# A change to a kernel

A Trainium2 kernel in Tile. Each change is traced through the code before it is run; then its result is given, and at the end why.

## The inputs

From the reference program:

~~~python
D_MODEL = 1024
BATCH = 1
SEQ = 2048
DEPTH = 2
N_MIXERS = 2
N_GLA = (DEPTH + 1) // N_MIXERS
N_RWKV = DEPTH // N_MIXERS
GLA_HEADS = 4
GLA_KEY_WIDTH = D_MODEL // 2
GLA_VAL_WIDTH = D_MODEL
GLA_DK = GLA_KEY_WIDTH // GLA_HEADS
GLA_DV = GLA_VAL_WIDTH // GLA_HEADS
GLA_GATE_RANK = 16
GLA_GATE_NORMALIZER = 16.0
GLA_CHUNK = 64
GLA_IN = 2 * GLA_KEY_WIDTH + 2 * GLA_VAL_WIDTH + GLA_GATE_RANK
RWKV_HEAD = 64
RWKV_WIDTH = D_MODEL
RWKV_HEADS = RWKV_WIDTH // RWKV_HEAD
RWKV_DECAY_RANK = 64
RWKV_ICLR_RANK = 64
RWKV_IN = 4 * RWKV_WIDTH + RWKV_DECAY_RANK + RWKV_ICLR_RANK
RMS_EPS = 1e-6
GN_EPS = 64e-5
kernel_name = "hybrid_gla_rwkv7_interleaved"
_first_inputs = setup_inputs
_narrow_inputs = setup_inputs
~~~

The reference program's inputs, by name, type and shape:

~~~text
x: float32 [1, 2048, 1024]
gla_pre_norm: float32 [1, 1024]
gla_w_in: float32 [1, 1024, 3088]
gla_w_alpha_up: float32 [1, 16, 512]
gla_b_alpha: float32 [1, 512]
gla_head_norm: float32 [1, 256]
gla_w_out: float32 [1, 1024, 1024]
gla_post_norm: float32 [1, 1024]
rwkv_pre_norm: float32 [1, 1024]
rwkv_w_in: float32 [1, 1024, 4224]
rwkv_mu: float32 [1, 4224]
rwkv_w0: float32 [1, 1024]
rwkv_w_decay_up: float32 [1, 64, 1024]
rwkv_a0: float32 [1, 1024]
rwkv_w_iclr_up: float32 [1, 64, 1024]
rwkv_k_k: float32 [1, 1024]
rwkv_k_a: float32 [1, 1024]
rwkv_r_k: float32 [1, 16, 64]
rwkv_ln_w: float32 [1, 1024]
rwkv_ln_b: float32 [1, 1024]
rwkv_w_out: float32 [1, 1024, 1024]
rwkv_post_norm: float32 [1, 1024]
~~~

## The kernel

This version passes the check below. Parts that the changes do not touch are left out, as marked.

~~~python
import math
from contextlib import ExitStack
import concourse.bass as bass
import concourse.tile as tile
from concourse import mybir
from concourse._compat import with_exitstack
F32 = mybir.dt.float32
F32R = mybir.dt.float32r
AF = mybir.ActivationFunctionType
ALU = mybir.AluOpType
PSUM = bass.MemoryType.PSUM
DRAM = bass.MemoryType.DRAM
P = 128
T = 2048
D = 1024
NK = D // P
HALF = 1024
NH = T // HALF
TB = 512
NTB = HALF // TB
C = 64
NC_ = TB // C
GH, GDK, GDV = 4, 128, 256
SC = 128
NS = TB // SC
NHP = 8
RMS_EPS = 1e-6
GN_EPS = 64e-5
KAPPA = math.exp(-0.5)
_INS = ["x", "gla_pre_norm", "gla_w_in", "gla_w_alpha_up", "gla_b_alpha", "gla_head_norm", "gla_w_out",
        "gla_post_norm", "rwkv_pre_norm", "rwkv_w_in", "rwkv_mu", "rwkv_w0", "rwkv_w_decay_up", "rwkv_a0",
        "rwkv_w_iclr_up", "rwkv_k_k", "rwkv_k_a", "rwkv_r_k", "rwkv_ln_w", "rwkv_ln_b", "rwkv_w_out",
        "rwkv_post_norm"]
_OUTS = [((1, T, D), "float32")]
class Trunk:
    def __init__(self, ctx, tc, ins, out):
        self.tc, self.nc, self.i, self.out = tc, tc.nc, ins, out
        self.sb = ctx.enter_context(tc.tile_pool(name="sb", bufs=1))
        self.pp = ctx.enter_context(tc.tile_pool(name="pp", bufs=1, space=PSUM))
        self.dr = ctx.enter_context(tc.tile_pool(name="dr", bufs=1, space=DRAM))
        self.n = 0
        self.last = {}
    BUFS = dict(R=4, ws=1, wh=2, wl=2, A=5, ra=3, ve=5, BK=5, bk=1, kx=3, rx=3, vx=2, sg=2, bv=2, ts=2, s=1, ce=1,
                a=1, kkx=1, sq=1, y=1, y2=1, AD=1, L=1, Tl=1, TD=1, TT=1, pp=1, wt=1, T=1, wa=1, up=2, st=4, cs=4, s1=8)
    PB = dict(pj=2, tp=2, x=1, ch=2, y=1)
    def t(self, tag, *shape, dt=F32):
        self.n += 1
        return self.sb.tile([P, *shape], dt, tag=tag, name=f"{tag}_{self.n}", bufs=self.BUFS[tag])
    def const(self, name, shape, dt=F32):
        return self.sb.tile(shape, dt, tag=name, name=name, bufs=1)
    def ps(self, tag, shape):
        self.n += 1
        return self.pp.tile(shape, F32, tag=tag, name=f"ps_{tag}_{self.n}", bufs=self.PB[tag])
    def mm(self, out, lhsT, rhs, start=True, stop=True):
        return self.nc.tensor.matmul(out, lhsT, rhs, start=start, stop=stop)
    def order(self, key, ins):
        prev = self.last.get(key)
        if prev is not None:
            self.tc.add_manual_dep(ins.ins, prev.ins.name,
                                   mybir.DependencyInfo(mybir.DependencyClass.NoSync, mybir.DependencyReason.DATA),
                                   reason="accumulation groups of one bank")
        self.last[key] = ins
    def mm3(self, out, lh, ll, rh, rl, nk, lsel, rsel, key=None, first=True, last=True):
        n = 3 * nk
        j = 0
        for k in range(nk):
            for a, b in ((lh, rh), (lh, rl), (ll, rh)):
                ins = self.mm(out, lsel(a, k), rsel(b, k), start=first and j == 0, stop=last and j == n - 1)
                if key is not None:
                    self.order(key, ins)
                j += 1
    def split(self, src, hi, lo):
        g = self.nc.gpsimd
        g.tensor_scalar(hi, src, 1.0, 0.0, op0=ALU.mult, op1=ALU.add)
        g.tensor_sub(lo, src, hi.bitcast(F32))
    def wblock(self, src, a, b):
        nc = self.nc
        w = a * b
        hi = self.t("wh", 1024, dt=F32R)
        lo = self.t("wl", 1024, dt=F32R)
        st = self.t("ws", 1024)[:, :w]
        nc.sync.dma_start(st.rearrange("p (k c) -> p k c", k=a), src.rearrange("(k p) c -> p k c", p=P))
        self.split(st, hi[:, :w], lo[:, :w])
        return (hi[:, :w].rearrange("p (k c) -> p k c", k=a), lo[:, :w].rearrange("p (k c) -> p k c", k=a))
    def setup(self):
        nc, i = self.nc, self.i
        g = nc.gpsimd
        nc.scalar.preload_act_table_set("natural_log_exp_and_others")
        ident = self.ident = self.const("ident", [P, P])
        g.memset(ident, 0.0)
        g.affine_select(out=ident, in_=ident, compare_op=ALU.not_equal, fill=1.0, base=0, pattern=[[-1, P]],
                        channel_multiplier=1)
        mk = self.mask = self.const("mask", [P, P])
        g.memset(mk, 1.0)
        for h in (0, 64):
            g.affine_select(out=mk[h:h + 64, 0:64], in_=mk[h:h + 64, 0:64], compare_op=ALU.is_gt, fill=0.0, base=0,
                            pattern=[[1, 64]], channel_multiplier=-1)
            g.affine_select(out=mk[h:h + 64, 64:128], in_=mk[h:h + 64, 64:128], compare_op=ALU.is_ge, fill=0.0,
                            base=0, pattern=[[1, 64]], channel_multiplier=-1)
        gm = self.gmask = self.t("AD", P)
# ... lines 101 to 117 left out
        X = mybir.AxisListType.X
# ... lines 119 to 128 left out
        rows = self.t("L", 1024)
# ... lines 130 to 157 left out
        self.x1 = [self.dr.tile([HALF, D], F32, tag=f"x1_{h}", name=f"x1_{h}", bufs=1) for h in range(NH)]
        self.h2 = [self.dr.tile([HALF, D], F32, tag=f"h2_{h}", name=f"h2_{h}", bufs=1) for h in range(NH)]
        self.ys = [[self.dr.tile([D, HALF], F32, tag=f"ys_{l}_{h}", name=f"ys_{l}_{h}", bufs=1) for h in range(NH)]
                   for l in range(2)]
    def rstd(self, ss, n):
        nc = self.nc
        w = ss.shape[1]
        u = self.t("s1", 8)
        nc.vector.tensor_scalar(u[:, 0:w], ss, 1.0 / n, RMS_EPS, op0=ALU.mult, op1=ALU.add)
        r = self.t("s1", 8)
        nc.gpsimd.tensor_tensor(r[:, 0:w], u[:, 0:w], self.nhalf.broadcast_to([P, w]), op=ALU.pow)
        return r[:, 0:w]
    def prenorm(self, src, gb, done):
        nc = self.nc
        hi = self.t("R", NK, TB, dt=F32R)
        lo = self.t("R", NK, TB, dt=F32R)
        done.append((hi, lo))
        n = 0
        for j in range(4):
            cols = slice(j * P, (j + 1) * P)
            xt = self.t(("bk", "L")[j % 2], D)
            nc.sync.dma_start(xt, src[cols, :])
            ss = self.t("s1", 8)
            nc.scalar.activation(lo[:, :, cols], xt.rearrange("p (k c) -> p k c", k=NK), AF.Square,
                                 accum_out=ss[:, 0:1])
            r = self.rstd(ss[:, 0:1], D)
            for kg in range(2):
                c2 = slice(kg * TB, (kg + 1) * TB)
                nc.vector.scalar_tensor_tensor(xt[:, c2], xt[:, c2], r, gb[kg], op0=ALU.mult, op1=ALU.mult)
            for kg in range(2):
                yield 0.2 + 0.1 * n
                tp = self.ps("tp", [P, 4, P])
                n += 1
# ... lines 191 to 195 left out
    def transposed(self, src, done):
        nc = self.nc
        n = 0
        for tb in range(NTB):
            hi = self.t("R", NK, TB, dt=F32R)
            lo = self.t("R", NK, TB, dt=F32R)
            for j in range(4):
                r0 = tb * TB + j * P
                xt = [self.t(t, TB) for t in ("kx", "rx")]
                for kg in range(2):
                    nc.sync.dma_start(xt[kg], src[r0:r0 + P, kg * TB:(kg + 1) * TB])
                for kg in range(2):
                    yield n / 16
                    n += 1
                    tp = self.ps("pj", [P, 4, P])
                    for k in range(4):
                        nc.tensor.transpose(tp[:, k, :], xt[kg][:, k * P:(k + 1) * P], self.ident)
                    o = hi[:, kg * 4:kg * 4 + 4, j * P:(j + 1) * P]
                    nc.scalar.copy(o, tp)
                    nc.vector.tensor_sub(lo[:, kg * 4:kg * 4 + 4, j * P:(j + 1) * P], tp, o.bitcast(F32))
            done.append((hi, lo))
    def outproj(self, ys, w, g, res, dst, g2=None, dst2=None):
        nc = self.nc
        gb = [self.t("ts", TB) for _ in range(2)]
        gb2 = [self.t("vx", TB) for _ in range(2)] if g2 is not None else None
        for v, t in ((g, gb), (g2, gb2)):
            for ch in range(2 if t else 0):
                nc.sync.dma_start(t[ch], v[0, ch * TB:(ch + 1) * TB].partition_broadcast(P))
        W = []
        for ch in range(2):
            rh = self.t("R", NK, TB, dt=F32R)
            rl = self.t("R", NK, TB, dt=F32R)
            for k in range(NK):
                st = self.t(("kx", "rx")[ch], TB)
                nc.sync.dma_start(st, w[k * P:(k + 1) * P, ch * TB:(ch + 1) * TB])
                nc.scalar.copy(rh[:, k, :], st)
                nc.vector.tensor_sub(rl[:, k, :], st, rh[:, k, :].bitcast(F32))
            W.append((rh, rl))
        c2 = lambda ch: slice(ch * TB, (ch + 1) * TB)
        for half in range(NH):
            for j in range(8):
                rows = slice(j * P, (j + 1) * P)
                lh, ll = self.wblock(ys[half][:, rows], NK, P)
                ss = self.t("s1", 8)
                py, o, xt = [], [], []
                for ch in range(2):
                    xt.append(self.t(("kx", "rx")[ch], TB))
                    nc.sync.dma_start(xt[ch], res[half][rows, c2(ch)])
                    py.append(self.ps(("pj", "tp")[ch], [P, TB]))
                    self.mm3(py[ch], lh, ll, *W[ch], NK, lambda a, k: a[:, k, :], lambda b, k: b[:, k, :])
                    o.append(self.t(("sq", "a")[ch], TB))
                    nc.scalar.activation(o[ch], py[ch], AF.Square, accum_out=ss[:, ch:ch + 1])
                nc.vector.tensor_add(ss[:, 2:3], ss[:, 0:1], ss[:, 1:2])
                r = self.rstd(ss[:, 2:3], D)
                for ch in range(2):
                    nc.vector.scalar_tensor_tensor(o[ch], py[ch], r, gb[ch], op0=ALU.mult, op1=ALU.mult)
                    nc.gpsimd.tensor_tensor(xt[ch], xt[ch], o[ch], op=ALU.add)
                    nc.sync.dma_start(dst[half][rows, c2(ch)], xt[ch])
                if g2 is None:
                    continue
                hs = [self.t(("kkx", "s")[ch], TB) for ch in range(2)]
                for ch in range(2):
                    nc.scalar.activation(hs[ch], xt[ch], AF.Square, accum_out=ss[:, 4 + ch:5 + ch])
                nc.vector.tensor_add(ss[:, 6:7], ss[:, 4:5], ss[:, 5:6])
                r = self.rstd(ss[:, 6:7], D)
                for ch in range(2):
                    nc.vector.scalar_tensor_tensor(hs[ch], xt[ch], r, gb2[ch], op0=ALU.mult, op1=ALU.mult)
                    nc.sync.dma_start(dst2[half][rows, c2(ch)], hs[ch])
    def sigmoid(self, o, src, bias=None):
        a = self.nc.scalar.activation
        if bias is None:
            a(o, src, AF.Exp, scale=-1.0)
        else:
            a(o, src, AF.Exp, scale=-1.0, bias=bias)
        a(o, o, AF.Ln, bias=self.one)
        a(o, o, AF.Exp, scale=-1.0)
    def gla(self):
        nc, i = self.nc, self.i
        w = i["gla_w_in"][0]
        gb = [self.t("bv", TB) for _ in range(2)]
        for kg in range(2):
            nc.sync.dma_start(gb[kg], i["gla_pre_norm"][0, kg * TB:(kg + 1) * TB].partition_broadcast(P))
        x = i["x"][0]
        hT = [[], []]
        pre = lambda half, tb: self.prenorm(x[half * HALF + tb * TB:half * HALF + (tb + 1) * TB, :], gb,
                                              hT[half])
        units = [(half, h, tbs) for half in range(NH)
                 for h, tbs in ((0, (0,)), (0, (1,)), (1, (0, 1)), (2, (0, 1)), (3, (0,)), (3, (1,)))]
        blocks, loaded = [], []
        for half, h, tbs in units:
            if h == 0:
                blocks.append((w[:, 3072:3088], NK, 16))
            o = (1024 + h * GDV, 1024 + h * GDV + P, h * P, 512 + h * P, 2048 + h * GDV, 2048 + h * GDV + P)
            blocks += [(w[:, c:c + P], NK, P) for c in o]
        def load():
            if blocks:
                loaded.append(self.wblock(*blocks.pop(0)))
        def take():
            load()
            return loaded.pop(0)
        load()
        self.merge(pre(0, 0))
        ads, prev = {}, []
        for u, (half, h, tbs) in enumerate(units):
            cur = []
            gens = [self.gla_rec(*p) for p in prev] + [self.gla_proj(u, half, h, tbs, hT[half], take, ads, cur)]
            if (h, tbs) == (0, (0,)):
                gens.append(pre(half, 1))
            if (h, tbs) == (3, (1,)) and half + 1 < NH:
                gens.append(pre(half + 1, 0))
            with self.tc.manual_schedule(engines={mybir.EngineType.PE}):
                self.merge(*gens)
            prev = [(half, h, tb, (k / len(tbs), 1 / len(tbs)), *c) for k, (tb, c) in enumerate(zip(tbs, cur))]
        self.merge(*(self.gla_rec(*p) for p in prev))
    def gla_proj(self, u, half, h, tbs, hT, take, ads, res):
# ... lines 311 to 313 left out
        def feat(pp, W, tb):
            nonlocal n
            for k in range(NK):
                yield n / tot
                n += 1
                for m, (a, b) in enumerate(((W[0], hT[tb][0]), (W[0], hT[tb][1]), (W[1], hT[tb][0]))):
                    self.mm(pp, a[:, k, :], b[:, k, :], start=k == 0 and m == 0, stop=k == NK - 1 and m == 2)
                if k == 2:
                    while late:
                        late.pop(0)()
        if h == 0:
            W = take()
            for tb in tbs:
                pa = self.ps("pj", [P, TB])
# ... lines 328 to 333 left out
        up = self.t("up", P)
# ... lines 335 to 366 left out
        for which in range(6):
            W = take()
            for tb, o in zip(tbs, res):
                pp = self.ps("pj", [P, NS, SC])
# ... lines 371 to 377 left out
                    def tokmajor(vT=vT, v=o[2][:, :, b * P:(b + 1) * P]):
                        pt = self.ps("tp", [P, NS, SC])
                        for m in range(NS):
                            nc.tensor.transpose(pt[:, m, :], vT[:, m, :], self.ident)
                        nc.vector.tensor_copy(v, pt)
# ... lines 383 to 397 left out
    def gla_rec(self, half, h, tb, span, q, k, v, sg, f):
        nc = self.nc
        at = lambda p: span[0] + span[1] * p
        Q = self.Q[h]
# ... lines 402 to 414 left out
        nc.vector.tensor_mul(att[64:128, :, 64:128], pa[64:128, :, 64:128],
                             self.gmask[64:128, 64:128].unsqueeze(1).broadcast_to([64, NS, 64]))
        Qb = self.t("y2", 2, GDV)
        Qf = self.t("y", 2, GDV)
        Qn = Qb[:, 1, :]
        nc.gpsimd.tensor_scalar(Qn, Q, f[:, 4:5], 0.0, op0=ALU.mult, op1=ALU.add)
        og = [self.t("BK", 2, GDV) for _ in range(2)]
        ss = self.t("s1", 8)
        po = None
        for n in range(NS):
            yield at(0.22 + 0.15 * n)
            if n % 2 == 0:
                po = self.ps(("y", "x")[n // 2], [P, 2, GDV])
            key = po.tensor.name
            pS = self.ps("ch", [P, GDV])
            self.mm(pS, kt[:, n, :], v[:, n, :])
            self.order(key, self.mm(po[:, n % 2, :], att[:, n, :], v[:, n, :], stop=False))
            self.order(key, self.mm(po[:, n % 2, :], q[:, n, :], Qn, start=False))
            nc.gpsimd.tensor_scalar(Qf[:, n % 2, :], Qn, f[:, n:n + 1], 0.0, op0=ALU.mult, op1=ALU.add)
            Qn = Q if n == NS - 1 else Qb[:, n % 2, :]
            nc.vector.scalar_tensor_tensor(Qn, pS, f[:, n:n + 1], Qf[:, n % 2, :], op0=ALU.mult, op1=ALU.add)
            if n % 2 == 1:
# ... lines 437 to 440 left out
                for m in range(2):
                    nc.vector.tensor_scalar(o[:, m, :], po[:, m, :], r[:, m:m + 1], None, op0=ALU.mult)
        for b in range(2):
            yield at(0.9 + 0.05 * b)
            pt = self.ps("tp", [P, NS, SC])
            for n in range(NS):
                nc.tensor.transpose(pt[:, n, :], og[n // 2][:, n % 2, b * P:(b + 1) * P], self.ident)
            oT = self.t(("sq", "BK")[b], TB)
            nc.vector.scalar_tensor_tensor(oT, pt.rearrange("p a b -> p (a b)"), self.v["gh"][:, b:b + 1], sg[b],
                                           op0=ALU.mult, op1=ALU.mult)
            r0 = h * GDV + b * P
            nc.sync.dma_start(self.ys[0][half][r0:r0 + P, tb * TB:(tb + 1) * TB], oT)
    def shifted(self, pp, blk, o):
        nc = self.nc
        ts = self.t("ts", 520)
        cr = self.carr[:, blk:blk + 1]
        nc.scalar.activation(ts[:, 1:TB + 1], pp, AF.Copy, scale=self.v["mu"][:, blk:blk + 1])
        nc.gpsimd.tensor_scalar(ts[:, 0:1], cr, 1.0, 0.0, op0=ALU.mult, op1=ALU.add)
        nc.gpsimd.tensor_scalar(cr, ts[:, TB:TB + 1], 1.0, 0.0, op0=ALU.mult, op1=ALU.add)
        nc.vector.scalar_tensor_tensor(o, pp, self.v["omu"][:, blk:blk + 1], ts[:, 0:TB], op0=ALU.mult, op1=ALU.add)
    def projw(self, hT, W, blk, outs):
        wh, wl = W
        for tb in range(NTB):
            pp = self.ps("pj", [P, TB])
            n = 0
            for k in range(NK):
                for a, b in ((wh, hT[tb][0]), (wh, hT[tb][1]), (wl, hT[tb][0])):
                    if n % 4 == 0:
                        yield (tb + n / 24) / NTB
                    self.mm(pp, a[:, k, :], b[:, k, :], start=n == 0, stop=n == 3 * NK - 1)
                    n += 1
            self.shifted(pp, blk, outs[tb])
    def rwkv(self):
        nc, i = self.nc, self.i
        w = i["rwkv_w_in"][0]
        N = NHP * NTB
        off = dict(kx=8, rx=0, vx=16, sg=24, wa=32)
        hT, up, tiles, built, loaded = [[], []], {}, {}, {}, []
        blocks, fills = [], {}
        for half in range(NH):
            first = half * (N + 2) - 2
            fills[first] = [("wa", half, 0), ("kx", half, 0)]
            fills[first + 1] = [("rx", half, 0), ("vx", half, 0)]
            for hp in range(NHP):
                n = first + 2 + NTB * hp
                nx = hp + 1 < NHP
                fills[n] = [("kx", half, hp + 1), ("rx", half, hp + 1)] * nx
                fills[n + 1] = [("sg", half, hp)] + [("vx", half, hp + 1)] * nx
            fills[first + N].append(fills[first + N + 1].pop(0))
        for n in sorted(fills):
            blocks += fills[n]
        def load():
            if blocks:
                b = blocks.pop(0)
                blk = off[b[0]] + b[2]
                loaded.append((b, blk, self.wblock(w[:, blk * P:(blk + 1) * P], NK, P)))
        def fill(n):
            cnt = len(fills.get(n, ()))
            for b in range(cnt):
                key, blk, W = loaded.pop(0)
                load()
                name, half, hp = key
                if name == "wa":
                    wa = self.t("wa", HALF)
                    o = [wa[:, tb * TB:(tb + 1) * TB] for tb in range(NTB)]
                else:
                    o = [self.t(name, TB) for _ in range(NTB)]
                tiles[key] = o
                for p in self.projw(hT[half], W, blk, o):
                    yield (b + p) / cnt
                if name == "wa":
                    for tb in range(NTB):
                        z = o[tb][0:64, :]
                        nc.scalar.activation(z, z, AF.Exp, scale=-2.0)
                        nc.vector.tensor_scalar(z, z, 1.0, None, op0=ALU.add)
                        nc.vector.reciprocal(z, z)
                        nc.vector.tensor_scalar(z, z, 2.0, -1.0, op0=ALU.mult, op1=ALU.add)
        def where(n):
            half, m = divmod(n, N + 2)
            return (half, *divmod(m, NTB)) if half < NH and m < N else None
        def load_up(hp):
            up[hp] = self.t("up", P)
            nc.sync.dma_start(up[hp][0:64, :], i["rwkv_w_decay_up"][0, :, hp * P:(hp + 1) * P])
            nc.sync.dma_start(up[hp][64:128, :], i["rwkv_w_iclr_up"][0, :, hp * P:(hp + 1) * P])
        def build(n):
            half, hp, tb = where(n)
            k, r, v = (tiles[t, half, hp][tb] for t in ("kx", "rx", "vx"))
            if tb == 0:
                load_up((hp + 1) % NHP)
            built[n] = yield from self.rbuild(hp, tb, tiles["wa", half, 0][tb], up[hp], k, r, v)
        def solve(n):
            ra, A, BK, ve, bv, pc, AD = built[n]
            yield from self.rsolve(ra, A, BK, AD)
        def rec(n):
            half, hp, tb = where(n)
            ra, A, BK, ve, bv, pc, AD = built.pop(n)
            yield from self.rrec(half, hp, tb, tiles["sg", half, hp][tb], ra, A, BK, ve, bv, pc)
        self.merge(self.transposed(self.h2[0], hT[0]))
        load()
        load_up(0)
        for n in range(-2, NH * (N + 2)):
            with self.tc.manual_schedule(engines={mybir.EngineType.PE}):
                self.merge(*([rec(n - 2)] if n > 1 and where(n - 2) else []),
                           *([solve(n - 1)] if n > 0 and where(n - 1) else []),
                           *([build(n)] if n >= 0 and where(n) else []), fill(n),
                           *([self.transposed(self.h2[1], hT[1])] if n == N - 1 else []))
    def merge(self, *gens):
        act = [[next(g, None), j, g] for j, g in enumerate(gens)]
        while True:
            act = [a for a in act if a[0] is not None]
            if not act:
                return
            a = min(act, key=lambda a: (a[0], a[1]))
            a[0] = next(a[2], None)
    def rbuild(self, hp, tb, wa, up, kx, rx, vx):
        nc = self.nc
        act, dve, pool = nc.scalar, nc.vector, nc.gpsimd
        col = lambda n: self.v[n][:, hp:hp + 1]
        V3 = lambda a: a.rearrange("p (c t) -> p c t", c=NC_)
        f1 = lambda a: a.rearrange("p c t -> p (c t)")
        yield 0.0
        pw = self.ps("tp", [P, TB])
        self.mm(pw, up[0:64, :], wa[0:64, :])
        s = self.t("s", NC_, C + 1)
        pool.memset(s[:, :, 0:1], 0.0)
        self.sigmoid(s[:, :, 1:C + 1], V3(pw), col("nw0"))
        ce = self.t("ce", NC_, C + 1)
        dve.tensor_tensor_scan(f1(ce), self.m520, f1(s), 0.0, op0=ALU.mult, op1=ALU.add)
        em = V3(f1(s)[:, 0:TB])
        act.activation(em, ce[:, :, 1:C + 1], AF.Exp, scale=KAPPA)
        ep = ce
        act.activation(f1(ep), f1(ce), AF.Exp, scale=-KAPPA)
        pc = self.t("cs", 8)
        pool.tensor_scalar(pc, ep[:, :, C], 1.0, 0.0, op0=ALU.mult, op1=ALU.add)
        pa = self.ps("tp", [P, TB])
        self.mm(pa, up[64:128, :], wa[64:128, :])
        a = self.t("a", TB)
        self.sigmoid(a, pa, col("na0"))
        kkx = self.t("kkx", TB)
        pool.tensor_scalar(kkx, kx, col("kk"), 0.0, op0=ALU.mult, op1=ALU.add)
        sq = self.t("sq", TB)
        act.activation(sq, kkx, AF.Square)
        yield 0.1
        pn = self.ps("tp", [P, TB])
        self.mm(pn, self.bo, sq)
        act.activation(sq, pn, AF.Ln, scale=2.0 ** 30)
        act.activation(sq, sq, AF.Exp, scale=-0.5, bias=self.c15)
        dve.scalar_tensor_tensor(kkx, sq, 1e12, kkx, op0=ALU.min, op1=ALU.mult)
        ra = self.t("ra", NC_, 2 * C)
        pool.tensor_tensor(ra[:, :, 0:C], V3(kkx), ep[:, :, 0:C], op=ALU.mult)
        ae = sq
        pool.tensor_tensor(ae, a, f1(em), op=ALU.mult)
        bk = self.t("bk", NC_, 3 * C)
        dve.scalar_tensor_tensor(bk[:, :, 0:C], V3(kkx), -1.0, V3(ae), op0=ALU.mult, op1=ALU.mult)
        act.copy(bk[64:128, :, 2 * C:], bk[64:128, :, 0:C])
        pool.tensor_scalar(a, a, col("ka"), col("oka"), op0=ALU.mult, op1=ALU.add)
        pool.tensor_tensor(kx, kx, a, op=ALU.mult)
        dve.tensor_mul(bk[:, :, C:2 * C], V3(kx), em)
        dve.tensor_mul(ra[:, :, C:], V3(rx), ep[:, :, 1:C + 1])
        yield 0.3
        dve.scalar_tensor_tensor(rx, rx, col("rk"), kx, op0=ALU.mult, op1=ALU.mult)
        H = (slice(0, 64), slice(64, 128))
        pv = self.ps("tp", [P, NC_, C])
        for c in range(NC_):
            if c % 4 == 0:
                yield 0.56 + c * 0.01
            for h in range(2):
                self.mm(pv[H[1 - h], c, :], vx[H[h], c * C:(c + 1) * C], self.cen[H[h], :])
        ve = []
# ... lines 610 to 614 left out
        A = [self.t("A", 4, 2, 2 * C) for _ in range(2)]
        lh = (bk[H[0], :, 0:2 * C], bk[H[1], :, C:3 * C])
# ... lines 617 to 627 left out
        BK = [self.t("BK", 4, 2, C) for _ in range(2)]
# ... lines 629 to 640 left out
        bv = self.t("bv", TB)
        dve.tensor_mul(bv, pb, vx)
        AD = self.t("AD", 32, NC_)
# ... lines 644 to 649 left out
    def rsolve(self, ra, A, BK, AD):
        nc = self.nc
        act, dve, pool = nc.scalar, nc.vector, nc.gpsimd
        H = (slice(0, 64), slice(64, 128))
        yield 0.0
        L = self.t("L", 32, 32)
        dve.transpose(L, AD.unsqueeze(2).broadcast_to([P, 32, 4, NC_]))
        Lr = L.rearrange("p t (m r) -> p t m r", r=4)
        Tl = self.t("Tl", 32, 8)
        dve.tensor_scalar(Tl, Lr[:, :, :, 0], self.m4[:, 0:1], None, op0=ALU.mult)
        for r in range(1, 4):
            dve.scalar_tensor_tensor(Tl, Lr[:, :, :, r], self.m4[:, r:r + 1], Tl, op0=ALU.mult, op1=ALU.add)
        for s in range(1, 31):
            n, w = 31 - s, (s + 3) // 4
            u = self.t("pp", 72)[:, 0:n * w].rearrange("p (t m) -> p t m", t=n)
            dve.tensor_mul(u, L[:, s + 1:32, s:s + 1].broadcast_to([P, n, w]),
                           Tl[:, s:s + 1, 0:w].broadcast_to([P, n, w]))
            dve.tensor_add(Tl[:, s + 1:32, 0:w], Tl[:, s + 1:32, 0:w], u)
        TD = self.t("TD", NC_, 32)
        dve.transpose(TD.rearrange("p c (m r) -> p m r c", r=4), Tl.rearrange("p t m -> p m t"))
        pool.tensor_tensor(TD, TD, self.id32.unsqueeze(1).broadcast_to([P, NC_, 32]), op=ALU.add)
        TT = self.t("TT", NC_, 32)
        dve.transpose(TT.rearrange("p c j -> p (c j)"), TD.rearrange("p c j -> p (c j)"))
        yield 0.70
        pW = self.ps("x", [P, NC_, 32])
        for c in range(NC_):
            for h in range(2):
                a0, a1 = slice(64 * h, 64 * h + 32), slice(64 * h + 32, 64 * h + 64)
                self.mm(pW[a1, c, :], A[c // 4][a0, c % 4, h, 32:64], TD[a0, c, :])
        Wt = self.t("wt", NC_, 32)
        for h in range(2):
            a1 = slice(64 * h + 32, 64 * h + 64)
            act.copy(Wt[a1], pW[a1])
        Ti = self.t("T", NC_, C)
        pool.tensor_scalar(Ti[:, :, 0:32], TD, self.m01[:, 0:1], 0.0, op0=ALU.mult, op1=ALU.add)
        pool.tensor_scalar(Ti[:, :, 32:64], TD, self.m01[:, 1:2], 0.0, op0=ALU.mult, op1=ALU.add)
        yield 0.76
        pT = self.ps("x", [P, NC_, 32])
        for c in range(NC_):
            for h in range(2):
                a1 = slice(64 * h + 32, 64 * h + 64)
                self.mm(pT[a1, c, :], TT[a1, c, :], Wt[a1, c, :])
        for h in range(2):
            a1 = slice(64 * h + 32, 64 * h + 64)
            act.copy(Ti[a1, :, 0:32], pT[a1])
        for h in range(2):
            for cg in range(2):
                pool.tensor_scalar(A[cg][H[h], :, h, 0:C], ra[H[h], cg * 4:cg * 4 + 4, 0:C], 1.0, 0.0, op0=ALU.mult,
                                   op1=ALU.add)
        for cg in range(2):
            yield 0.83 + 0.07 * cg
            pX = self.ps("x", [P, 4, 2, C])
            for cc in range(4):
                c = cg * 4 + cc
                for h in range(2):
                    self.mm(pX[H[h], cc, 0, :], Ti[H[h], c, :], BK[cg][H[h], cc, h, :])
                    self.mm(pX[H[h], cc, 1, :], Ti[H[h], c, :], A[cg][H[h], cc, h, C:])
            for h in range(2):
                act.copy(BK[cg][H[h], :, h, :], pX[H[h], :, 0, :])
                act.copy(A[cg][H[h], :, h, C:], pX[H[h], :, 1, :])
    def rrec(self, half, hp, tb, g, ra, A, BK, ve, bv, pc):
        nc = self.nc
        act, dve, pool = nc.scalar, nc.vector, nc.gpsimd
        H = (slice(0, 64), slice(64, 128))
        col = lambda n: self.v[n][:, hp:hp + 1]
        yield 0.0
        S = self.S[:, hp, :]
        act.copy(ve[0][H[0], 0, 0, :], S[H[0]])
        act.copy(ve[0][H[1], 0, 1, :], S[H[1]])
        py = self.ps("y", [P, NC_, C])
        key = py.tensor.name
        for c in range(NC_):
            p_c = pc[:, c:c + 1]
            cg, cc = c // 4, c % 4
            yield 0.03 + c * 0.11
            pe = self.ps("ch", [P, C])
            for h in range(2):
                self.mm(pe[H[h]], A[cg][:, cc, h, 0:C], ve[cg][:, cc, h, :])
            act.copy(ve[cg][H[0], cc, 0, :], pe[H[0]])
            act.copy(ve[cg][H[1], cc, 1, :], pe[H[1]])
            yield 0.08 + c * 0.11
            pS = self.ps("ch", [P, C])
            for h in range(2):
                self.mm(pS[H[h]], BK[cg][:, cc, h, :], ve[cg][:, cc, h, :])
            sp = self.t("st", C)
            pool.tensor_scalar(sp, S, p_c, 0.0, op0=ALU.mult, op1=ALU.add)
            for h in range(2):
                self.order((key, h), self.mm(py[H[h], c, :], S[H[h]], ra[H[h], c, C:], stop=False))
                self.order((key, h), self.mm(py[H[h], c, :], ve[cg][:, cc, h, :], A[cg][:, cc, h, C:],
                                                  start=False))
            if c < NC_ - 1:
                for h in range(2):
                    dve.scalar_tensor_tensor(ve[(c + 1) // 4][H[h], (c + 1) % 4, h, :], pS[H[h]], p_c[H[h]], sp[H[h]], op0=ALU.mult,
                                             op1=ALU.add)
                Sn = self.t("st", C)
            else:
                Sn = self.S[:, hp, :]
            dve.scalar_tensor_tensor(Sn, pS, p_c, sp, op0=ALU.mult, op1=ALU.add)
            S = Sn
        y = self.t("y", TB)
        pyf = py.rearrange("p c t -> p (c t)")
        act.copy(y, pyf)
        y2 = self.t("y2", TB)
        act.activation(y2, pyf, AF.Square)
        yield 0.95
        pn = self.ps("ch", [P, TB])
        self.mm(pn, self.bo, y2)
        act.activation(y2, pn, AF.Ln, scale=1.0 / C, bias=self.geps)
        act.activation(y2, y2, AF.Exp, scale=-0.5)
        pool.tensor_tensor(y, y, y2, op=ALU.mult)
        dve.scalar_tensor_tensor(y, y, col("lw"), bv, op0=ALU.mult, op1=ALU.add)
        self.sigmoid(y2, g)
        pool.tensor_tensor(g, g, y2, op=ALU.mult)
        dve.scalar_tensor_tensor(y, y, col("lb"), g, op0=ALU.add, op1=ALU.mult)
        nc.sync.dma_start(self.ys[1][half][hp * P:(hp + 1) * P, tb * TB:(tb + 1) * TB], y)
@with_exitstack
def trunk_kernel(ctx: ExitStack, tc: tile.TileContext, ins: dict, out: bass.AP):
    k = Trunk(ctx, tc, ins, out)
    k.setup()
    rows = lambda a, h: a[0, h * HALF:(h + 1) * HALF, :]
    k.gla()
    both = lambda a: [rows(a, h) for h in range(NH)]
    k.outproj(k.ys[0], ins["gla_w_out"][0], ins["gla_post_norm"], both(ins["x"]), k.x1, ins["rwkv_pre_norm"], k.h2)
    k.rwkv()
    k.outproj(k.ys[1], ins["rwkv_w_out"][0], ins["rwkv_post_norm"], k.x1, both(out))
def kernel(**inputs):
    import numpy as _np
    import concourse.bacc as _bacc
    from concourse.bass_utils import run_bass_kernel_spmd as _run
    nc = _bacc.Bacc("TRN2", target_bir_lowering=False, num_devices=1)
    arrays, args = {}, {}
    for name in _INS:
        a = _np.ascontiguousarray(inputs[name])
        arrays[f"in_{name}_dram"] = a
        args[name] = nc.dram_tensor(f"in_{name}_dram", a.shape, mybir.dt.from_np(a.dtype), kind="ExternalInput").ap()
    shape, dtype = _OUTS[0]
    out = nc.dram_tensor("out_0_dram", shape, mybir.dt.from_np(_np.dtype(dtype)), kind="ExternalOutput").ap()
    with tile.TileContext(nc, schedule_with_timeline_sim=True) as tc:
        trunk_kernel(tc, args, out)
    r = _run(nc, [arrays], core_ids=[0])
    return r.results[0]["out_0_dram"]
~~~

## The check

Each version is built for the chip and then run in the instruction-level simulator with its race detector on. The run must end, and the outputs must be finite and agree with the reference within bounds. A version can fail by a data race, a semaphore race, a deadlock, NaN or inf, wrong values, a read of memory that it has not written, or a refusal by the build. The simulator fills memory that was never written with NaN and refuses most reads of bytes that still belong to an earlier tile. Tile gives a tile its slot at its first write; tiles of one tag take their slots in the order in which the code first writes them, while other ready work may be reordered; a deadlock over slots is found when the kernel is built.

## Change 1, to the kernel above

~~~diff
--- before.py
+++ after.py
@@ -232,17 +232,27 @@
                 nc.vector.tensor_sub(rl[:, k, :], st, rh[:, k, :].bitcast(F32))
             W.append((rh, rl))
         c2 = lambda ch: slice(ch * TB, (ch + 1) * TB)
+        nxt = None
         for half in range(NH):
             for j in range(8):
                 rows = slice(j * P, (j + 1) * P)
-                lh, ll = self.wblock(ys[half][:, rows], NK, P)
+                if nxt is None:
+                    nxt = self.wblock(ys[half][:, rows], NK, P)
+                lh, ll = nxt
+                nxt = None
+                if j < 7:
+                    nxt = self.wblock(ys[half][:, (j + 1) * P:(j + 2) * P], NK, P)
                 ss = self.t("s1", 8)
                 py, o, xt = [], [], []
                 for ch in range(2):
                     xt.append(self.t(("kx", "rx")[ch], TB))
                     nc.sync.dma_start(xt[ch], res[half][rows, c2(ch)])
                     py.append(self.ps(("pj", "tp")[ch], [P, TB]))
-                    self.mm3(py[ch], lh, ll, *W[ch], NK, lambda a, k: a[:, k, :], lambda b, k: b[:, k, :])
+                    for k in range(NK):
+                        if k % 2 == 0:
+                            yield
+                        for m, (a, b) in enumerate(((lh, W[ch][0]), (lh, W[ch][1]), (ll, W[ch][0]))):
+                            self.mm(py[ch], a[:, k, :], b[:, k, :], start=k == 0 and m == 0, stop=k == NK - 1 and m == 2)
                     o.append(self.t(("sq", "a")[ch], TB))
                     nc.scalar.activation(o[ch], py[ch], AF.Square, accum_out=ss[:, ch:ch + 1])
                 nc.vector.tensor_add(ss[:, 2:3], ss[:, 0:1], ss[:, 1:2])
@@ -465,59 +475,60 @@
             n = 0
             for k in range(NK):
                 for a, b in ((wh, hT[tb][0]), (wh, hT[tb][1]), (wl, hT[tb][0])):
-                    if n % 4 == 0:
-                        yield (tb + n / 24) / NTB
+                    if n % 6 == 0:
+                        yield
                     self.mm(pp, a[:, k, :], b[:, k, :], start=n == 0, stop=n == 3 * NK - 1)
                     n += 1
             self.shifted(pp, blk, outs[tb])
-    def rwkv(self):
+    def rwkv(self, out):
         nc, i = self.nc, self.i
         w = i["rwkv_w_in"][0]
         N = NHP * NTB
         off = dict(kx=8, rx=0, vx=16, sg=24, wa=32)
         hT, up, tiles, built, loaded = [[], []], {}, {}, {}, []
-        blocks, fills = [], {}
+        blocks = []
         for half in range(NH):
-            first = half * (N + 2) - 2
-            fills[first] = [("wa", half, 0), ("kx", half, 0)]
-            fills[first + 1] = [("rx", half, 0), ("vx", half, 0)]
+            blocks += [(n, half, 0) for n in ("wa", "kx", "rx", "vx")]
             for hp in range(NHP):
-                n = first + 2 + NTB * hp
                 nx = hp + 1 < NHP
-                fills[n] = [("kx", half, hp + 1), ("rx", half, hp + 1)] * nx
-                fills[n + 1] = [("sg", half, hp)] + [("vx", half, hp + 1)] * nx
-            fills[first + N].append(fills[first + N + 1].pop(0))
-        for n in sorted(fills):
-            blocks += fills[n]
+                blocks += [("kx", half, hp + 1), ("rx", half, hp + 1)] * nx + [("sg", half, hp)]
+                blocks += [("vx", half, hp + 1)] * nx
         def load():
             if blocks:
                 b = blocks.pop(0)
                 blk = off[b[0]] + b[2]
                 loaded.append((b, blk, self.wblock(w[:, blk * P:(blk + 1) * P], NK, P)))
-        def fill(n):
-            cnt = len(fills.get(n, ()))
-            for b in range(cnt):
-                key, blk, W = loaded.pop(0)
-                load()
-                name, half, hp = key
-                if name == "wa":
-                    wa = self.t("wa", HALF)
-                    o = [wa[:, tb * TB:(tb + 1) * TB] for tb in range(NTB)]
-                else:
-                    o = [self.t(name, TB) for _ in range(NTB)]
-                tiles[key] = o
-                for p in self.projw(hT[half], W, blk, o):
-                    yield (b + p) / cnt
-                if name == "wa":
-                    for tb in range(NTB):
-                        z = o[tb][0:64, :]
-                        nc.scalar.activation(z, z, AF.Exp, scale=-2.0)
-                        nc.vector.tensor_scalar(z, z, 1.0, None, op0=ALU.add)
-                        nc.vector.reciprocal(z, z)
-                        nc.vector.tensor_scalar(z, z, 2.0, -1.0, op0=ALU.mult, op1=ALU.add)
+        def stream():
+            load()
+            for half in range(NH):
+                yield from self.transposed(self.h2[half], hT[half])
+                for _ in range(4 + 4 * NHP - 3):
+                    key, blk, W = loaded.pop(0)
+                    load()
+                    name, _, hp = key
+                    if name == "wa":
+                        wa = self.t("wa", HALF)
+                        o = [wa[:, tb * TB:(tb + 1) * TB] for tb in range(NTB)]
+                    else:
+                        o = [self.t(name, TB) for _ in range(NTB)]
+                    tiles[key] = o
+                    yield from self.projw(hT[half], W, blk, o)
+                    if name == "wa":
+                        for tb in range(NTB):
+                            z = o[tb][0:64, :]
+                            nc.scalar.activation(z, z, AF.Exp, scale=-2.0)
+                            nc.vector.tensor_scalar(z, z, 1.0, None, op0=ALU.add)
+                            nc.vector.reciprocal(z, z)
+                            nc.vector.tensor_scalar(z, z, 2.0, -1.0, op0=ALU.mult, op1=ALU.add)
+            yield from out
+        filler = stream()
+        def fill(cnt):
+            for c in range(cnt):
+                yield c / cnt
+                next(filler, None)
         def where(n):
-            half, m = divmod(n, N + 2)
-            return (half, *divmod(m, NTB)) if half < NH and m < N else None
+            half, m = divmod(n, N + 1)
+            return (half, *divmod(m, NTB)) if 0 <= half < NH and m < N else None
         def load_up(hp):
             up[hp] = self.t("up", P)
             nc.sync.dma_start(up[hp][0:64, :], i["rwkv_w_decay_up"][0, :, hp * P:(hp + 1) * P])
@@ -533,24 +544,32 @@
             yield from self.rsolve(ra, A, BK, AD)
         def rec(n):
             half, hp, tb = where(n)
-            ra, A, BK, ve, bv, pc, AD = built.pop(n)
-            yield from self.rrec(half, hp, tb, tiles["sg", half, hp][tb], ra, A, BK, ve, bv, pc)
-        self.merge(self.transposed(self.h2[0], hT[0]))
-        load()
+            ra, A, BK, ve, bv, pc, AD = built[n]
+            built[n] = yield from self.rrec(hp, ra, A, BK, ve, pc)
+            built[n] += (bv,)
+        def post(n):
+            half, hp, tb = where(n)
+            yield from self.rpost(half, hp, tb, tiles["sg", half, hp][tb], *built.pop(n))
         load_up(0)
-        for n in range(-2, NH * (N + 2)):
+        for _ in range(16 + 4 * 16 + 1):
+            next(filler)
+        blk = 2 * NTB * NK // 2
+        for n in range(NH * (N + 1) + 2):
+            m = n % (N + 1)
+            cnt = 16 if m < N - 2 else (8, 16 + 16, 32)[m - (N - 2)] if n < N + 1 else (8, 16, 24)[min(m - (N - 2), 2)]
             with self.tc.manual_schedule(engines={mybir.EngineType.PE}):
-                self.merge(*([rec(n - 2)] if n > 1 and where(n - 2) else []),
-                           *([solve(n - 1)] if n > 0 and where(n - 1) else []),
-                           *([build(n)] if n >= 0 and where(n) else []), fill(n),
-                           *([self.transposed(self.h2[1], hT[1])] if n == N - 1 else []))
+                self.merge(*(g(n - d) for d, g in ((3, post), (2, rec), (1, solve), (0, build)) if where(n - d)),
+                           fill(cnt))
+        for _ in filler:
+            pass
+    SLOTS = 16
     def merge(self, *gens):
         act = [[next(g, None), j, g] for j, g in enumerate(gens)]
         while True:
             act = [a for a in act if a[0] is not None]
             if not act:
                 return
-            a = min(act, key=lambda a: (a[0], a[1]))
+            a = min(act, key=lambda a: (int(a[0] * self.SLOTS + 1e-6), a[1]))
             a[0] = next(a[2], None)
     def rbuild(self, hp, tb, wa, up, kx, rx, vx):
         nc = self.nc
@@ -707,7 +726,7 @@
             for h in range(2):
                 act.copy(BK[cg][H[h], :, h, :], pX[H[h], :, 0, :])
                 act.copy(A[cg][H[h], :, h, C:], pX[H[h], :, 1, :])
-    def rrec(self, half, hp, tb, g, ra, A, BK, ve, bv, pc):
+    def rrec(self, hp, ra, A, BK, ve, pc):
         nc = self.nc
         act, dve, pool = nc.scalar, nc.vector, nc.gpsimd
         H = (slice(0, 64), slice(64, 128))
@@ -721,13 +740,13 @@
         for c in range(NC_):
             p_c = pc[:, c:c + 1]
             cg, cc = c // 4, c % 4
-            yield 0.03 + c * 0.11
+            yield c / 8
             pe = self.ps("ch", [P, C])
             for h in range(2):
                 self.mm(pe[H[h]], A[cg][:, cc, h, 0:C], ve[cg][:, cc, h, :])
             act.copy(ve[cg][H[0], cc, 0, :], pe[H[0]])
             act.copy(ve[cg][H[1], cc, 1, :], pe[H[1]])
-            yield 0.08 + c * 0.11
+            yield (c + 0.5) / 8
             pS = self.ps("ch", [P, C])
             for h in range(2):
                 self.mm(pS[H[h]], BK[cg][:, cc, h, :], ve[cg][:, cc, h, :])
@@ -751,7 +770,12 @@
         act.copy(y, pyf)
         y2 = self.t("y2", TB)
         act.activation(y2, pyf, AF.Square)
-        yield 0.95
+        return y, y2
+    def rpost(self, half, hp, tb, g, y, y2, bv):
+        nc = self.nc
+        act, dve, pool = nc.scalar, nc.vector, nc.gpsimd
+        col = lambda n: self.v[n][:, hp:hp + 1]
+        yield 0.07
         pn = self.ps("ch", [P, TB])
         self.mm(pn, self.bo, y2)
         act.activation(y2, pn, AF.Ln, scale=1.0 / C, bias=self.geps)
@@ -769,9 +793,10 @@
     rows = lambda a, h: a[0, h * HALF:(h + 1) * HALF, :]
     k.gla()
     both = lambda a: [rows(a, h) for h in range(NH)]
-    k.outproj(k.ys[0], ins["gla_w_out"][0], ins["gla_post_norm"], both(ins["x"]), k.x1, ins["rwkv_pre_norm"], k.h2)
-    k.rwkv()
-    k.outproj(k.ys[1], ins["rwkv_w_out"][0], ins["rwkv_post_norm"], k.x1, both(out))
+    for _ in k.outproj(k.ys[0], ins["gla_w_out"][0], ins["gla_post_norm"], both(ins["x"]), k.x1, ins["rwkv_pre_norm"],
+                       k.h2):
+        pass
+    k.rwkv(k.outproj(k.ys[1], ins["rwkv_w_out"][0], ins["rwkv_post_norm"], k.x1, both(out)))
 def kernel(**inputs):
     import numpy as _np
     import concourse.bacc as _bacc
~~~

### Trace

1. The hunks, in order.
- `outproj`: becomes a generator; prefetches the next `wblock` (`wh`/`wl` 2 slots, `ws` 1); replaces `mm3` by inline matmuls with a bare `yield` every second `k`.
- `projw`: yields at `n % 6 == 0`, without a value.
- `rwkv`: takes `out`; `fills` becomes one list `blocks`; `stream()` chains `transposed`, 33 blocks per half, then `out`; `fill(cnt)` advances it. A prelude calls `next(filler)` `16 + 4 * 16 + 1` times. `where` uses period N+1; a `post` stage is added at distance 3. Tags touched: `kx` 3, `rx` 3, `vx` 2, `sg` 2, `bv` 2, `wa` 1, `R` 4, PSUM `pj` 2.
- `merge`: progress is quantised to 16 slots.
- `rrec`/`rpost`: the tail is split off; `y`, `y2` (1 slot each) and `bv` live on to the next round.
- `trunk_kernel`: drives the first `outproj` by a loop and hands the second to `rwkv`.

2. `outproj`. At j=0, `nxt` is filled for row 0, then again for row 1 before row 0's matmuls; two `wh` and two `wl` tiles are live against 2 slots. The block for j+2 is requested in the next trip, after row j's matmuls are emitted. At j=7 no prefetch is made, so half 1 reloads with `rows` of half 1. The three products per `k` have the same operand pairs as `mm3` with `start` at k=0,m=0 and `stop` at k=7,m=2. `py` uses different tags for the two `ch`, hence different banks. Nothing goes wrong here.

3. Yields of `projw`. `n` runs 0..23 per `tb`; `n % 6 == 0` at 0, 6, 12, 18, so 4 per `tb` and 8 per block with `NTB` = 2. `transposed` yields 2·4·2 = 16 times. The block list per half: wa, kx0, rx0, vx0, then kx1, rx1, sg0, vx1, then kx2, rx2, sg1, vx2, and so on to sg7: 4 + 28 + 1 = 33, equal to `4 + 4 * NHP - 3`. A half is 16 + 264 = 280 yields.

4. The prelude against that count. 81 calls stop at yield 81: 16 of `transposed`, 64 of blocks, and the first yield of block index 8. 64/8 = 8 blocks fully emitted: wa, kx0, rx0, vx0, kx1, rx1, sg0, vx1. `blk = 2 * NTB * NK // 2` is 16 and is not used. The per-round counts disagree with it: 16 calls per round is two blocks, and 14·16 + 8 = 232 is exactly what remains of half 0 after 16 + 32 + 1 = 49 calls (280 − 49 = 231, plus one into the next `transposed`). So the rounds fit a prelude of 4 blocks, and the prelude emits 8. The mismatch is in the pace, not in the keys: `tiles[...]` is filled early, so no lookup fails. The question is whether the slots hold.

5. Slots in the prelude. After the transposes have released theirs:
- `vx`, 2 slots: vx0 tb0, vx0 tb1 fill both. vx1 tb0 is the third and needs vx0 tb0 freed; vx1 tb1 is the fourth and needs vx0 tb1 freed.
- `kx`, 3 slots: kx1 tb1 is the fourth and needs kx0 tb0 freed. `rx` likewise.
The readers are in `rbuild`: `self.mm(pv[H[1 - h], c, :], vx[H[h], c * C:(c + 1) * C], self.cen[H[h], :])` and `dve.tensor_mul(bv, pb, vx)`. vx0 tb0 is read by `build(0)`, emitted in round 0; vx0 tb1 by `build(1)`, emitted in round 1. The first write into vx1 tb0 is the last line of `shifted`, `nc.vector.scalar_tensor_tensor(o, pp, ...)`, which also reads `pp`. While it waits, its `pj` bank stays taken.

6. Could the waiting work simply be overtaken? The prelude is outside `manual_schedule`, so `build(0)` may be taken ahead there. Inside the rounds PE order is fixed by the code, so round 0 has to be walked. Generators: `build(0)` at 0.0 and `fill(16)` at 0/16. With `int(a[0] * 16)`: build slot 0 goes first (`pw`, `pa`), pausing at 0.1, slot 1. Then fill's slot 0 calls `next(filler)`: the first six matmuls of kx2 tb0 into a new `pj` tile. Only later, at 0.56 (slot 8), come the `pv` matmuls that read `vx`.

7. The `pj` tile of kx2 tb0. The two preceding `pj` tiles are those of vx1 tb0 and vx1 tb1. To have a bank free, at least vx1 tb0's `shifted` must finish, which needs vx0 tb0 released, which needs `build(0)`'s `pv` matmuls. Those stand after kx2 tb0's matmuls in the fixed PE order. The chain closes on itself: kx2 matmul → `pj` bank → write of vx1 tb0 → release of vx0 tb0 → `pv` matmul → (PE order) kx2 matmul.

8. Does any freedom break that cycle? Were vx1 tb1 to finish first, its slot comes from vx0 tb1, read by `build(1)` in round 1, later still; and writes of one tag go in code order. Earlier `pj` users are stuck as well: kx1 tb1 waits on kx0 tb0, which `build(0)` modifies at `pool.tensor_tensor(kx, kx, a, op=ALU.mult)` after slot 1. Even granting `build(0)` whole, round 0's 16 calls emit kx2 and rx2 entirely (yield 81 to 97). kx2 tb0 is the fifth `kx` tile and needs kx0 tb1, whose reader is `build(1)`; rx2's matmuls need a `pj` bank behind it, and in round 1 the first matmuls of sg1, which need a bank after rx2's, precede the `pn` matmul of `build(1)` on PE. The second cycle stands independently. More `pj` banks do not exist: `PB` is unchanged at 2.

9. The `post` stage and `bv`. `bv` of build n was last read in the round of rec, n+2; it is now read by `rpost` in round n+3, with 2 slots. The write of bv(n) then waits for post(n−2) in round n+1, holding the bank of `pb` meanwhile. In round n+1 `post` resumes at 0.07, slot 1, before build's slot 1, and only `pw`, `pa` come between. Whether the second `tp` bank suffices depends on left-out lines of `rbuild`; this stays open, and would be of the same kind if it failed.

10. `y`, `y2`. rec(n) writes them at its end; `rpost` reads them at slot 1 of the next round, and the next rec writes its own at its end, so one slot each is enough. But `gla_rec` uses are long over by then. `rpost` receives `y, y2, bv` in the order that `built[n] += (bv,)` gives. This closes.

11. Indices of the rounds. `where(n - d)` for n=0, d=3 gives `divmod(-3, 17)` = (−1, 14), rejected by `0 <= half`. At the last n = 35, d=3 gives 32 = (1, 15), the final item, so every item gets its `post`. The rest of `stream` is drained after the loop.

12. Weighing. The arithmetic of the groups, the keys and the stage order hold. The prelude runs four blocks too far for `vx` 2, `kx` 3 and `pj` 2, and the in-order PE stream of round 0 puts a matmul needing a bank before the matmuls whose completion frees it. That is met on every schedule and at build time, ahead of any value being computed. The forecast is a slot deadlock; the open `bv` point ranks behind it and points the same way.

Verdict before the run: it deadlocks (chance of passing: 4 in 100).

### Result

The version deadlocked.

~~~text
DeadlockException: Deadlock detected!
Tile up_1584_8639 (needed by I-8640, InstDMACopy from kernel.py::534) is waiting for a slot of tag 'up' of pool 'sb' (bufs=2); all of that tag's slots are held by up_1336_7199, up_1453_7918.
Tile s_1534_8289 (needed by I-8290, InstMemset from kernel.py::584) is waiting for a slot of tag 's' of pool 'sb' (bufs=1); all of that tag's slots are held by s_1455_7923.
Tile kkx_1539_8306 (needed by I-8307, InstTensorScalarPtr from kernel.py::599) is waiting for a slot of tag 'kkx' of pool 'sb' (bufs=1); all of that tag's slots are held by kkx_1460_7940.
Tile kx_1415_7642 (needed by I-7702, InstTensorScalarPtr from kernel.py::470) is waiting for a slot of tag 'kx' of pool 'sb' (bufs=3); all of that tag's slots are held by kx_1387_7437, kx_1388_7438, kx_1414_7641.
Tile ps_pj_1434_7779 (needed by I-7780, InstMatmult from kernel.py::55) is waiting for a slot of tag 'pj' of pool 'pp' (bufs=2); all of that tag's slots are held by ps_pj_1418_7673, ps_pj_1427_7741.
Tile rx_1424_7710 (needed by I-7770, InstTensorScalarPtr from kernel.py::470) is waiting for a slot of tag 'rx' of pool 'sb' (bufs=3); all of that tag's slots are held by rx_1396_7505, rx_1397_7506, rx_1423_7709.
Tile ts_1435_7804 (needed by I-7806, InstTensorScalarPtr from kernel.py::468) is waiting for a slot of tag 'ts' of pool 'sb' (bufs=2); all of that tag's slots are held by ts_1419_7698, ts_1428_7766.
Tile ws_1449_7909 (needed by I-7910, InstDMACopy from kernel.py::82) is waiting for a slot of tag 'ws' of pool 'sb' (bufs=1); all of that tag's slots are held by ws_1440_7841.
Tile wh_1438_7839 (needed by I-7843, InstTensorScalarPtr from kernel.py::74) is waiting for a slot of tag 'wh' of pool 'sb' (bufs=2); all of that tag's slots are held by wh_1420_7703, wh_1429_7771.
If the tiles on a line above must be live at the same time, raise bufs= for their tag or give some of them another tag.
  line 812, in kernel: with tile.TileContext(nc, schedule_with_timeline_sim=True) as tc:
~~~

## Trying a fix

Steps 4 and 5 found it: four blocks too many. `kx_1415` waits behind `kx_1387`, `kx_1388`, `kx_1414`; `rx_1424` likewise. Their banks `ps_pj_1418` and `ps_pj_1427` therefore block `ps_pj_1434`, already in the prelude. Round 16's count of 32 repeats the excess; the rpost yield and tail count need matching.

~~~diff
--- before.py
+++ after.py
@@ -552,10 +552,10 @@
             yield from self.rpost(half, hp, tb, tiles["sg", half, hp][tb], *built.pop(n))
         load_up(0)
-        for _ in range(16 + 4 * 16 + 1):
+        for _ in range(16 + 4 * 8 + 1):
             next(filler)
         blk = 2 * NTB * NK // 2
         for n in range(NH * (N + 1) + 2):
             m = n % (N + 1)
-            cnt = 16 if m < N - 2 else (8, 16 + 16, 32)[m - (N - 2)] if n < N + 1 else (8, 16, 24)[min(m - (N - 2), 2)]
+            cnt = 16 if m < N - 2 else (8, 16 + 16, 16)[m - (N - 2)] if n < N + 1 else (4, 4, 24)[min(m - (N - 2), 2)]
             with self.tc.manual_schedule(engines={mybir.EngineType.PE}):
                 self.merge(*(g(n - d) for d, g in ((3, post), (2, rec), (1, solve), (0, build)) if where(n - d)),
@@ -776,5 +776,5 @@
         act, dve, pool = nc.scalar, nc.vector, nc.gpsimd
         col = lambda n: self.v[n][:, hp:hp + 1]
-        yield 0.07
+        yield 0.0
         pn = self.ps("ch", [P, TB])
         self.mm(pn, self.bo, y2)
~~~

Both halves now lead by four blocks. `rpost` at slot 0 releases `bv` and `sg` before `fill` needs a `pj` bank. The tail counts 4, 4 start `out` at the end of round 32, so its matmuls follow the post that releases `ts`; its half 1 reads come after every store. No slot is added. Left-out `rbuild` lines and the `tp` banks remain the main risk. Chance of passing: 77 in 100.

The patched version passed the check.

The run confirms that the patch cures the fault; the patched version was not run on a chip. None of the prelude cut, the count of 16 for round 16, the tail counts 4, 4 and `yield 0.0` is proven needed by itself. Given up is part of the overlap: 71 of the 128 yields of `outproj` now come after the rounds. `blk` is still unused.

## Why change 1 failed

The rule, from the task: a tile gets its slot at its first write, and tiles of one tag are first written in code order. A block that runs further ahead of its readers than its tag has slots therefore waits with its `pj` bank held, and the wait never ends if a matmul that those readers need stands on PE behind one that needs a bank when no bank can come free before that wait ends. The patched version has such waits too: the `sg` tile of `hp` 1, `tb` 1 is computed in round 3 and waits for `post` in round 4, which now comes ahead of `fill` there. Before the change, `fills` kept clear of the deadlock: two blocks at most in any round, and only four blocks before `build(0)`.

On a chip. The build stops while the instructions are being ordered, so no program exists and nothing reaches a chip.

The trace in hindsight. The forecast was right. Steps 9 and 12 each make a false claim, and neither touched the forecast.

Step 12 says that the stage order holds. After round 32 the filler has been called 625 times, 65 past the 560 yields of the two halves, so `outproj` has already emitted its loads of the first two row blocks of `ys[1][1]`, while `post` for `hp` 7, `tb` 0 of half 1 comes only in round 34. Those loads stand in the code before the write that they need. In the patched version `outproj` has had 57 calls by the end of round 35, and its loads for half 1 begin at call 65.

Step 9 says that only `pw` and `pa` come between. In slot 0 the first matmuls of `rec` and a call of `fill`, which can need a `pj` bank, also precede `post` at 0.07. The step left the `bv` doubt open; the patched version keeps `bv=2` and passes with `post` at 0.0.

Step 4's fit of the rounds to four blocks is right for half 0 alone: after a prelude of 49 calls, round 16's count of 32 would leave half 1 six blocks ahead. Steps 4, 5 and 8 decided the case. Recounted: 16 + 264 = 280 yields, 14·16 + 8 = 232 and 280 − 49 = 231 all hold. Step 7 closes its cycle through `vx` and `pv`; the message shows the `kx`, `rx` link of step 8 earlier in code order, with the `sg` block already short of a bank, and `pn` comes before `pv`. Step 12's "met on every schedule" agrees with a stop at build.

To carry over. When a change lets a generator run ahead before the loop that consumes its tiles, count the blocks it emits against each tag's slots and the PSUM banks, and check which consumer matmuls the fixed PE order puts behind a bank wait.
